# A change to a kernel

A Trainium2 kernel in Tile. Each change is traced through the code before it is run; then its result is given, and at the end why.

## The inputs

From the reference program:

~~~python
D_MODEL = 1024
BATCH = 1
SEQ = 256
DEPTH = 2
N_MIXERS = 4
HEAD_DIM = 64
N_HEADS_GROUP = D_MODEL // (N_MIXERS * HEAD_DIM)
GROUP_WIDTH = N_HEADS_GROUP * HEAD_DIM
MIX_WIDTH = N_MIXERS * GROUP_WIDTH
Q_BLK = 128
GRID_W = 64
NA_ROWS = 8
NA_COLS = 16
DIFF_QK_DIM = HEAD_DIM // 2
DIL_PATTERNS = ((128, 1), (512, 4), (2048, 16))
MLA_Q_RANK = D_MODEL // 4
MLA_KV_RANK = D_MODEL // 8
MLA_NOPE = HEAD_DIM
MLA_ROPE = HEAD_DIM // 2
MLA_V = HEAD_DIM
ROPE_THETA = 10000.0
T5_BUCKETS = 32
T5_MAX_DIST = 1024
T5_HEADS = 2 * N_HEADS_GROUP
D_FF = ((8 * D_MODEL + 3 * 256 - 1) // (3 * 256)) * 256
IN_WIDTH = 9 * GROUP_WIDTH + MLA_Q_RANK + MLA_KV_RANK + MLA_ROPE
EPS = 1e-6
SB_HEADS = D_MODEL // HEAD_DIM
SW_Q_HEADS = D_MODEL // HEAD_DIM
SW_KV_HEADS = max(1, SW_Q_HEADS // 8)
SW_GROUP = SW_Q_HEADS // SW_KV_HEADS
SW_IN = (SW_Q_HEADS + 2 * SW_KV_HEADS) * HEAD_DIM
WINDOW = 128
BLOCK = 128
ROPE_THETA_2 = 500000.0
ROT_DIM = HEAD_DIM // 4
N_MIXERS_2 = 2
def setup_inputs(seed=0):
    out = dict(first_inputs(seed))
    for name, value in second_inputs(seed + 1).items():
        if name != "x":
            out[name + "_2"] = value
    return out
def setup_inputs(seed=0):
    import zlib
    import numpy as np
    out = dict(_drawn_inputs(seed))
    spreads = {}
    factors = {'na_rpb': 3.742,
     'mla_q_norm': 8.0,
     'mla_kv_norm': 5.839,
     'norm_gains_2': 2.668,
     'sw_q_gain_2': 8.0,
     'sw_k_gain_2': 8.0,
     'sw_sinks_2': 125.171}
    for name, (base, spread) in spreads.items():
        noise = np.random.default_rng([zlib.crc32(name.encode()), seed]).standard_normal(out[name].shape)
        drawn = base * np.exp(spread * noise) if base else spread * noise
        out[name] = __import__('jax').numpy.asarray(drawn.astype(out[name].dtype))
    for name, factor in factors.items():
        out[name] = (out[name] * factor).astype(out[name].dtype)
    return out
~~~

## The kernel

This version passes the check below. Parts that the changes do not touch are left out, as marked.

~~~python
import math
from contextlib import ExitStack
import numpy as np
import concourse.bass as bass
import concourse.tile as tile
from concourse import mybir
from concourse._compat import with_exitstack
F32 = mybir.dt.float32
F32R = mybir.dt.float32r
BF16 = mybir.dt.bfloat16
I32 = mybir.dt.int32
AF = mybir.ActivationFunctionType
ALU = mybir.AluOpType
PSUM = bass.MemoryType.PSUM
D = 1024
S = 256
DEPTH = 2
NF = 22
DFF = NF * 128
EPS = 1e-6
NEG = -1e30
STAGES = 99
UNITS_PER_CHUNK = 2
def weight_units():
    units = []
    def add(key, name, idx, k0, nk, c0, nc):
        units.append((key, name, idx, k0, nk, c0, nc))
    def ffn(tag, gate, up, down):
        def dn(f):
            add((tag, "d", f), down[0], down[1], f, 1, 0, D)
# ... lines 31 to 42 left out
    def qkv(tag, name, idx, qc, kc, vc, parts="vqk"):
        for part in parts:
            if part == "v":
                for j in range(2):
                    add((tag, "v", j), name, idx, 4 * j, 4, vc, 256)
            else:
                c = qc if part == "q" else kc
                for j in range(2):
                    add((tag, part, j), name, idx, 0, 8, c + 128 * j, 128)
    for l in range(DEPTH):
        for j in range(4):
            add((("low", l), j), "w_in", (l,), 2 * j, 2, 2304, 416)
        for m, parts in ((1, "v"), (None, ""), (1, "qk"), (0, "vqk"), (2, "vqk")):
            if m is None:
                add((("uq", l), 0), "w_uq", (l,), 0, 2, 0, 384)
                add((("ukv", l), 0), "w_ukv", (l,), 0, 1, 0, 512)
            else:
                b = 768 * m
                qkv(("mix", l, m), "w_in", (l,), b, b + 256, b + 512, parts)
# ... lines 62 to 64 left out
    for i in range(DEPTH):
        n = "ffn_w_gate_up_2"
        ffn(("ffn2", i, 0), (n, (i, 0), 0), (n, (i, 0), DFF), ("ffn_w_down_2", (i, 0)))
        if i == 0:
            for g, parts in ((0, "v"), (1, "v"), (0, "qk"), (1, "qk"), (2, "vqk"), (3, "vqk")):
                qkv(("sb", g), "sb_w_in_2", (0,), 256 * g, D + 256 * g, 2 * D + 256 * g, parts)
            for k in range(8):
                add((("sbo",), k), "sb_w_out_2", (0,), k, 1, 0, D)
        else:
            for g in (4, 0, 1, 2, 3):
                for j in range(2):
# ... lines 76 to 80 left out
C_ID = 0
C_NA = C_ID + 128
C_SW = C_NA + 64
C_NU = C_SW + 384
C_RQ = C_NU + 128
C_RK = C_RQ + 64
C_IF = C_RK + 64
C_END = C_IF + 8
C_SB = C_END
C_LC = C_SB + 384
C_ALL = C_LC + 384
R_QG = 0
R_KG = 64
R_SI = 128
R_LA = 144
R_MQ = R_LA + 256
R_MK = R_MQ + 512
R_SU = R_MK + 256
R_END = R_SU + 128
# ... lines 100 to 127 left out
def t5_buckets():
    rel = np.arange(-255, 256)
    n = np.abs(rel)
    large = 8 + (np.log(np.maximum(n, 1) / 8) / math.log(128) * 8).astype(np.int64)
    return np.where(rel > 0, 16, 0) + np.where(n < 8, n, np.minimum(large, 15))
def two_pi_parts():
    parts, rest = [], 2 * math.pi
    for _ in range(4):
        m, e = math.frexp(rest)
        part = math.ldexp(math.floor(m * 256), e - 8)
        parts.append(part)
        rest -= part
    parts.append(float(np.float32(rest)))
    return parts
@with_exitstack
def kernel_body(ctx: ExitStack, tc: tile.TileContext, x_in, wst, gains, rows, pos, rpb, t5, cst_in, out):
    nc = tc.nc
    PE, ACT, DVE, POOL = nc.tensor, nc.scalar, nc.vector, nc.gpsimd
    pc = ctx.enter_context(tc.tile_pool(name="const", bufs=1))
    wk = ctx.enter_context(tc.tile_pool(name="work", bufs=2))
    pp = ctx.enter_context(tc.tile_pool(name="psum", bufs=4, space=PSUM))
    units = weight_units()
    chunks = []
    at = 0
    slot = []
# ... lines 153 to 161 left out
    raw = {}
    split = {}
    done = {"load": 0, "split": 0}
    held = [False]
    RAW_BUFS, W_BUFS, LIVE = 3, 7, 6
    def load_chunk(c):
        off, n = chunks[c]
        t = wk.tile([128, n], F32, name="raw", tag="raw", bufs=RAW_BUFS)
        nc.sync.dma_start(out=t, in_=wst[off:off + 128 * n].rearrange("(p n) -> p n", p=128))
        raw[c] = t
    def loads_to(c):
        while done["load"] <= min(c, len(chunks) - 1):
            load_chunk(done["load"])
            done["load"] += 1
    def split_piece(n, engine):
        ch, o, w = slot[n]
        loads_to(ch + RAW_BUFS - 1)
        hi = wk.tile([128, w], F32R, name="wh", tag="wh", bufs=W_BUFS)
        lo = wk.tile([128, w], F32R, name="wl", tag="wl", bufs=W_BUFS)
        src = raw[ch][:, o:o + w]
        ACT.activation(out=hi, in_=src, func=AF.Copy)
        engine.tensor_tensor(out=lo, in0=src, in1=hi.bitcast(F32), op=ALU.subtract)
        split[n] = (hi, lo)
        if n + 1 == len(slot) or slot[n + 1][0] != ch:
            del raw[ch]
    def ahead(n, engine=None):
        while done["split"] <= min(n, len(units) - 1):
            split_piece(done["split"], engine or DVE)
            done["split"] += 1
    def unit(key):
        n = index[key]
        ahead(n)
        return split[n]
    def pump(live=None, engine=None):
        while not held[0] and len(split) < (live or LIVE) and done["split"] < len(units):
            ahead(done["split"], engine)
    def free(key):
        del split[index[key]]
        pump()
    cst = pc.tile([128, C_END], F32, name="cst")
    row = pc.tile([128, R_END], F32, name="row")
    x = pc.tile([128, 2, D], F32, name="x")
    hh = pc.tile([128, 2, 8, 128], F32R, name="hh")
    hl = pc.tile([128, 2, 8, 128], F32R, name="hl")
    ident = cst[:, C_ID:C_ID + 128]
    zero = pc.tile([128, 1], F32, name="zero")
    mhalf = pc.tile([128, 8], F32, name="mhalf")
    maskb = pc.tile([128, 384], BF16, name="maskb")
    identb = pc.tile([128, 128], BF16, name="identb")
    bias_d = pc.tile([128, 4, 384], F32, name="bias_d")
    bias_c = pc.tile([128, 4, 384], F32, name="bias_c")
    lam = pc.tile([128, 2], F32, name="lam")
    rope = pc.tile([128, 2, 2, 8], F32, name="rope")
    def small(w, name):
        return wk.tile([128, w], F32, name=name, tag=name, bufs=3)
    def gbank(name):
        return pp.tile([128, 512], F32, name=name, tag="g", bufs=4)
    def dbank(name):
        return pp.tile([128, 512], F32, name=name, tag="d", bufs=4)
    def bc(ap, shape):
        return ap.to_broadcast(shape)
    def rsqrt_guess(v, w, div):
        h, y = small(8, "rh")[:, :w], small(8, "ry")[:, :w]
        POOL.tensor_tensor(out=y, in0=v, in1=mhalf[:, :w], op=ALU.pow)
        DVE.tensor_scalar(out=h, in0=v, scalar1=-0.5, scalar2=None, op0=ALU.mult)
        return y, h, div
    def rsqrt_step(y, h, div, w):
        t, z = small(8, "rt")[:, :w], small(8, "rz")[:, :w]
        f = div ** 0.5
        if w == 1:
            DVE.scalar_tensor_tensor(out=t, in0=y, scalar=h, in1=y, op0=ALU.mult, op1=ALU.mult)
        else:
            DVE.tensor_tensor(out=t, in0=y, in1=y, op=ALU.mult)
            DVE.tensor_tensor(out=t, in0=t, in1=h, op=ALU.mult)
        DVE.tensor_scalar(out=t, in0=t, scalar1=f, scalar2=1.5 * f, op0=ALU.mult, op1=ALU.add)
        DVE.tensor_tensor(out=z, in0=t, in1=y, op=ALU.mult)
        return z
    def rsqrt(v, w, div):
        return rsqrt_step(*rsqrt_guess(v, w, div), w)
    gain_t = {}
    gain_n = [0]
    def gains_to(n):
        while gain_n[0] <= min(n, 10):
            t = wk.tile([128, D], F32, name="gb", tag="gb", bufs=2)
            nc.sync.dma_start(out=t, in_=gains[gain_n[0]:gain_n[0] + 1, :].broadcast_to([128, D]))
            gain_t[gain_n[0]] = t
            gain_n[0] += 1
    def x_rstd(i):
        ss = small(2, "ss")
        for j in range(2):
            jk = wk.tile([128, 512], F32, name="junk", tag="t", bufs=3)
            ACT.activation(out=jk, in_=x[:, i, j * 512:(j + 1) * 512], func=AF.Square, accum_out=ss[:, j:j + 1])
        v = small(1, "sv")
        DVE.tensor_scalar(out=v, in0=ss[:, 0:1], scalar1=ss[:, 1:2], scalar2=EPS * D, op0=ALU.add, op1=ALU.add)
        return rsqrt(v, 1, D)
    xns = {}
    def norm_pre(n, i):
        r = x_rstd(i)
        for j in range(2):
            xn = wk.tile([128, 512], F32, name="xn", tag="p", bufs=3)
            sl = slice(j * 512, (j + 1) * 512)
            DVE.scalar_tensor_tensor(out=xn, in0=x[:, i, sl], scalar=r, in1=gain_t[n][:, sl], op0=ALU.mult, op1=ALU.mult)
            xns[i, j] = xn
        if i == 1:
            del gain_t[n]
            gains_to(n + 2)
    def norm_post(i):
        for j in range(2):
            xn = xns.pop((i, j))
            ps = gbank("tp")
            for k in range(4):
                PE.transpose(ps[:, k * 128:(k + 1) * 128], xn[:, k * 128:(k + 1) * 128], ident)
            hilo(ps, hh[:, i, 4 * j:4 * j + 4, :].rearrange("p k t -> p (k t)"),
                 hl[:, i, 4 * j:4 * j + 4, :].rearrange("p k t -> p (k t)"))
    def finish(i, banks, scale, nxt):
        for j in range(2):
            residual(i, j, banks[i][j], scale)
        if nxt == 4:
# ... lines 280 to 283 left out
            nxt = 5
        if nxt is not None:
            norm_pre(nxt, i)
        else:
            for j in range(2):
                sl = slice(j * 512, (j + 1) * 512)
                nc.sync.dma_start(out=out[0, i * 128:(i + 1) * 128, sl], in_=x[:, i, sl])
    def residual(i, j, ps, scale=None):
        sl = slice(j * 512, (j + 1) * 512)
        if scale is None:
            DVE.tensor_tensor(out=x[:, i, sl], in0=ps, in1=x[:, i, sl], op=ALU.add)
        else:
            DVE.scalar_tensor_tensor(out=x[:, i, sl], in0=ps, scalar=scale, in1=x[:, i, sl], op0=ALU.mult, op1=ALU.add)
    def mm3(ps, lh, ll, rh, rl, first, last):
        PE.matmul(ps, lhsT=lh, rhs=rh, start=first, stop=False)
        PE.matmul(ps, lhsT=ll, rhs=rh, start=False, stop=False)
        PE.matmul(ps, lhsT=lh, rhs=rl, start=False, stop=last)
    def gemm_a(key, ps):
        wh, wl = unit(key)
        for k in range(8):
            sl = slice(k * 128, (k + 1) * 128)
            mm3(ps, wh[:, sl], wl[:, sl], hh[:, :, k, :], hl[:, :, k, :], k == 0, k == 7)
            if k == 3:
                yield
        free(key)
        yield
    def gemm_b(keys, outs, n, nk, tiles=(0, 1)):
        for i in tiles:
            for u, key in enumerate(keys):
                wh, wl = unit(key)
                for kk in range(nk):
                    k = u * nk + kk
                    sl = slice(kk * n, (kk + 1) * n)
                    mm3(outs[i], hh[:, i, k, :], hl[:, i, k, :], wh[:, sl], wl[:, sl], k == 0, k == 7)
                if i == 1:
                    free(key)
                yield
    def rows_product(key, ah, al, banks, i, first=False, last=False, halves=(0, 1)):
        wh, wl = unit(key)
        tk = slice(i * 128, (i + 1) * 128)
        for j in halves:
            sl = slice(j * 512, (j + 1) * 512)
            mm3(banks[i][j], ah[:, tk], al[:, tk], wh[:, sl], wl[:, sl], first, last)
        if i == 1 and 1 in halves:
            free(key)
    SKEW = 5
    def rows_steps(keys, acts, scale, nxt):
        banks = [[dbank("o") for _ in range(2)] for _ in range(2)]
        n = len(keys)
        def ready(c):
            while acts(c) is None:
                yield "wait"
# ... lines 336 to 346 left out
        held[0] = True
# ... lines 348 to 351 left out
        held[0] = False
        pump(W_BUFS, POOL)
        held[0] = True
        for c in range(n - SKEW + 1, n - 2):
            rows_product(keys[c], *acts(c), banks, 1)
            if c == n - SKEW + 1:
                held[0] = False
                pump(W_BUFS, POOL)
                held[0] = True
        rows_product(keys[n - 2], *acts(n - 2), banks, 1, halves=(0,))
        rows_product(keys[n - 1], *acts(n - 1), banks, 1, last=True, halves=(0,))
        if nxt is not None:
            norm_post(0)
        rows_product(keys[n - 2], *acts(n - 2), banks, 1, halves=(1,))
        rows_product(keys[n - 1], *acts(n - 1), banks, 1, last=True, halves=(1,))
        finish(1, banks, scale, nxt)
        held[0] = False
        pump()
    def hilo(src, hi, lo):
        ACT.activation(out=hi, in_=src, func=AF.Copy)
        DVE.tensor_tensor(out=lo, in0=src, in1=hi.bitcast(F32), op=ALU.subtract)
    def act_tiles():
        return (wk.tile([128, 256], F32R, name="ah", tag="ah", bufs=8),
                wk.tile([128, 256], F32R, name="al", tag="al", bufs=8))
    def drain(gen):
        for _ in gen:
            pass
    def ffn(tag, scale, nxt):
        if tag == ("ffn", 0):
            load_hank(1)
        acts = {}
        heads = [gbank("gu") for _ in range(2)]
# ... lines 384 to 390 left out
        for i in range(2):
            sg = wk.tile([128, 256], F32, name="sg", tag="sg", bufs=2)
# ... lines 393 to 397 left out
        def steps(n):
            for _ in range(n):
                next(down, None)
        for f in range(2, NF):
            ps = gbank("gu")
            drain(gemm_a((tag, "g", f), ps[:, 0:256]))
            if f == 2:
                pt = gbank("aT")
                for i in range(2):
                    for g in range(2):
                        PE.transpose(pt[:, g * 256 + i * 128:g * 256 + (i + 1) * 128], sgs[i][:, g * 128:(g + 1) * 128], ident)
                for g in range(2):
                    acts[g] = act_tiles()
                    hilo(pt[:, g * 256:(g + 1) * 256], *acts[g])
            if f == 3:
                steps(2)
            if f == 12 and tag == ("ffn", 0):
                na_bias(1)
            drain(gemm_a((tag, "u", f), ps[:, 256:512]))
            sg = wk.tile([128, 256], F32, name="sg", tag="sg", bufs=2)
            ACT.activation(out=sg, in_=ps[:, 0:256], func=AF.Silu)
            DVE.tensor_tensor(out=sg, in0=ps[:, 256:512], in1=sg, op=ALU.mult)
            acts[f] = act_tiles()
            hilo(sg, *acts[f])
            if 3 <= f < NF - 1:
                steps(2)
                acts.pop(f - 4, None)
        drain(down)
    def pipeline(tasks, fill, rate, lag=1):
        n = len(tasks)
        fill.rate = rate
        for t in range(n + 2 * lag):
            if t < n:
                tasks[t][0]()
            fill()
            if 0 <= t - 2 * lag < n:
                tasks[t - 2 * lag][2]()
            fill()
            if 0 <= t - lag < n:
                tasks[t - lag][1]()
            fill()
    class Filler:
        def __init__(self, gen):
            self.gen = gen
            self.seen = set()
            self.credit = 0.0
            self.rate = 1.0
        def step(self):
            v = next(self.gen, "end")
            if v == "end":
                return None
            if v is not None:
                self.seen.add(v)
            return v != "wait"
        def __call__(self, n=None):
            self.credit = min(self.credit + (self.rate if n is None else n), 3.0)
            while self.credit >= 1.0:
                self.credit -= 1.0
                if not self.step():
                    break
        def until(self, mark):
            while mark not in self.seen:
                assert self.step() is not None, mark
    def softmax_rows(ps, widths, t, mn, p, sm, bias, start=None):
        for b, (sl, bb) in enumerate(zip(widths, bias)):
            DVE.tensor_tensor_reduce(out=t[:, sl], in0=ps[:, sl], in1=bb, scale=-1.0,
                                     scalar=1e30 if start is None else start,
                                     op0=ALU.add, op1=ALU.min, accum_out=mn[:, b:b + 1])
            ACT.activation(out=p[:, sl], in_=t[:, sl], func=AF.Exp, scale=-1.0, bias=mn[:, b:b + 1],
                           accum_out=sm[:, b:b + 1])
    HALVES = (slice(0, 256), slice(256, 512))
    def transposed_p(p, n):
        ps = gbank("pT")
        return ps
    na_t, hanks = {}, {}
    def load_hank(l):
        hanks[l] = []
        for h in range(4):
            t = wk.tile([128, 6, 64], F32, name="hank", tag="qk", bufs=6)
            for rl in range(2):
                nc.sync.dma_start(out=t[rl * 64:(rl + 1) * 64],
                                  in_=bass.AP(rpb.tensor, rpb.offset + ((l * 4 + h) * 15 + 5 - rl) * 127,
                                              [[1, 64], [127, 6], [1, 64]]))
            hanks[l].append(t)
    def na_bias(l):
        na_t[l] = []
        for h in range(4):
            t = wk.tile([128, 6, 64], F32, name="na", tag="na", bufs=4)
            DVE.tensor_tensor(out=t, in0=hanks[l][h][:, :, ::-1],
                              in1=cst[:, C_NA:C_NA + 64].unsqueeze(1).to_broadcast([128, 6, 64]), op=ALU.add)
            na_t[l].append(t)
    def first_attention(l, nxt):
        marks = {}
        vt, qt, kt = {}, {}, {}
        mix = {k: None for k in range(8)}
        def qkv_fill(m, scale):
            ps = dbank("v")
            yield from gemm_b([(("mix", l, m), "v", j) for j in range(2)], [ps[:, 0:256], ps[:, 256:512]], 256, 4)
            t = wk.tile([128, 2, 256], F32, name="v", tag="v", bufs=3)
            ACT.activation(out=t.rearrange("p a b -> p (a b)"), in_=ps, func=AF.Copy)
            vt[m] = t
            for part, store in (("q", qt), ("k", kt)):
                ps = dbank(part)
                for j in range(2):
                    yield from gemm_a((("mix", l, m), part, j), ps[:, j * 256:(j + 1) * 256])
                t = wk.tile([128, 2, 256], F32, name="qk", tag="qk", bufs=6)
                ACT.activation(out=t.rearrange("p a b -> p (a b)"), in_=ps, func=AF.Copy,
                               scale=scale if part == "q" else 1.0)
                store[m] = t
            yield ("qkv", m)
        def out_fill():
            while mix[2] is None:
                yield "wait"
            order = (6, 7, 2, 3, 0, 1, 4, 5)
            yield from rows_steps([(("wo", l), k) for k in order], lambda c: mix[order[c]], None, nxt)
            yield "out"
        def all_fill():
            yield from qkv_fill(1, 32.0 ** -0.5)
            yield from qkv_fill(0, 0.125)
            yield from qkv_fill(2, 0.125)
            yield from out_fill()
        fill = Filler(all_fill())
        lows = [(("low", l), j) for j in range(4)]
        cqh = wk.tile([128, 2, 3, 128], F32R, name="cqh", tag="cqh", bufs=1)
        cql = wk.tile([128, 2, 3, 128], F32R, name="cql", tag="cql", bufs=1)
        kcat, qcat, v3 = [], [], wk.tile([128, 2, 256], F32, name="v", tag="v", bufs=3)
        def low(i):
            ps = dbank("low")
            for u, key in enumerate(lows):
                wh, wl = unit(key)
                for kk in range(2):
                    k = 2 * u + kk
                    sl = slice(kk * 416, (kk + 1) * 416)
                    mm3(ps[:, 0:416], hh[:, i, k, :], hl[:, i, k, :], wh[:, sl], wl[:, sl], k == 0, k == 7)
                if i == 1:
                    free(key)
            ss = small(2, "ss")
            jk = wk.tile([128, 512], F32, name="junk", tag="t", bufs=3)
            ACT.activation(out=jk[:, 0:256], in_=ps[:, 0:256], func=AF.Square, accum_out=ss[:, 0:1])
            ACT.activation(out=jk[:, 256:384], in_=ps[:, 256:384], func=AF.Square, accum_out=ss[:, 1:2])
            v = small(2, "sw")
            DVE.tensor_scalar(out=v[:, 0:1], in0=ss[:, 0:1], scalar1=EPS * 256, scalar2=None, op0=ALU.add)
            DVE.tensor_scalar(out=v[:, 1:2], in0=ss[:, 1:2], scalar1=2.0, scalar2=EPS * 256, op0=ALU.mult, op1=ALU.add)
            r = rsqrt(v, 2, 256)
            c = wk.tile([128, 384], F32, name="cqn", tag="p", bufs=3)
            DVE.scalar_tensor_tensor(out=c[:, 0:256], in0=ps[:, 0:256], scalar=r[:, 0:1],
                                     in1=row[:, R_MQ + 256 * l:R_MQ + 256 * (l + 1)], op0=ALU.mult, op1=ALU.mult)
            DVE.scalar_tensor_tensor(out=c[:, 256:384], in0=ps[:, 256:384], scalar=r[:, 1:2],
                                     in1=row[:, R_MK + 128 * l:R_MK + 128 * (l + 1)], op0=ALU.mult, op1=ALU.mult)
            kc = wk.tile([128, 4, 96], F32, name="kcat", tag="cat", bufs=4)
            t = wk.tile([128, 2, 2, 16], F32, name="rt", tag="rt2", bufs=1)
# ... lines 549 to 552 left out
            def four(ap):
                return ap.unsqueeze(1).to_broadcast([128, 4, 16])
            POOL.tensor_tensor(out=kc[:, :, 64:80], in0=four(t[:, 0, 0, :]), in1=four(t[:, 1, 1, :]), op=ALU.subtract)
            POOL.tensor_tensor(out=kc[:, :, 80:96], in0=four(t[:, 0, 1, :]), in1=four(t[:, 1, 0, :]), op=ALU.add)
            kcat.append(kc)
            return c
        def low_t(i, c):
            ps = gbank("tp")
            for k in range(3):
                PE.transpose(ps[:, k * 128:(k + 1) * 128], c[:, k * 128:(k + 1) * 128], ident)
            hilo(ps[:, 0:384], cqh[:, i].rearrange("p k t -> p (k t)"), cql[:, i].rearrange("p k t -> p (k t)"))
        def up(i):
# ... lines 565 to 576 left out
            qc = wk.tile([128, 4, 96], F32, name="qcat", tag="cat", bufs=4)
            ACT.activation(out=qc[:, :, 0:64], in_=q3[:, :, 0:64], func=AF.Copy, scale=96.0 ** -0.5)
            t = wk.tile([128, 2, 4, 2, 16], F32, name="rtq", tag="rtq", bufs=1)
            for j in range(2):
                cs = cst[:, C_RQ + 32 * i + 16 * j:C_RQ + 32 * i + 16 * j + 16]
                cs = cs.unsqueeze(1).unsqueeze(1).to_broadcast([128, 4, 2, 16])
                DVE.tensor_tensor(out=t[:, j], in0=q3[:, :, 64:96].rearrange("p h (a b) -> p h a b", a=2), in1=cs, op=ALU.mult)
            POOL.tensor_tensor(out=qc[:, :, 64:80], in0=t[:, 0, :, 0, :], in1=t[:, 1, :, 1, :], op=ALU.subtract)
            POOL.tensor_tensor(out=qc[:, :, 80:96], in0=t[:, 0, :, 1, :], in1=t[:, 1, :, 0, :], op=ALU.add)
            k3 = p2.rearrange("p (h d) -> p h d", h=4)
            ACT.activation(out=kcat[i][:, :, 0:64], in_=k3[:, :, 0:64], func=AF.Copy)
            DVE.tensor_copy(out=v3[:, i].rearrange("p (h d) -> p h d", h=4), in_=k3[:, :, 64:128])
            qcat.append(qc)
        def cat_t(cat, store, hp):
            ps = gbank("tp")
            for h in range(2):
                for i in range(2):
                    o = (2 * h + i) * 128
                    PE.transpose(ps[0:96, o:o + 128], cat[i][:, 2 * hp + h, :], ident)
            t = wk.tile([128, 2, 256], F32, name="qk", tag="qk", bufs=6)
            ACT.activation(out=t[0:96].rearrange("p a b -> p (a b)"), in_=ps[0:96, :], func=AF.Copy)
            store[3, hp] = t
        c0 = low(0)
        fill(2)
        norm_post(1)
        pump()
        c1 = low(1)
        low_t(0, c0)
        fill(2)
        up(0)
        low_t(1, c1)
        fill(2)
        up(1)
        if l == 0:
            prepare_more()
        fill(3)
        for hp in range(2):
            cat_t(qcat, qt, hp)
            cat_t(kcat, kt, hp)
            fill(1)
        vt[3] = v3
        state = {}
        def scores(m, h, c=None):
            ps = gbank("s")
            for i in range(2):
                if m == 3:
                    q, k, pr = qt[3, h // 2][:, h % 2], kt[3, h // 2][:, h % 2], slice(0, 96)
                elif c is None:
                    q, k, pr = qt[m][:, h // 2], kt[m][:, h // 2], slice((h % 2) * 64, (h % 2) * 64 + 64)
                else:
                    o = (h % 2) * 64 + 32 * c
                    q, k, pr = qt[m][:, h // 2], kt[m][:, h // 2], slice(o, o + 32)
                PE.matmul(ps[:, i * 256:(i + 1) * 256], lhsT=q[pr, i * 128:(i + 1) * 128], rhs=k[pr, :], start=True, stop=True)
            p = wk.tile([128, 512], F32, name="p", tag="p", bufs=3)
            mn, sm, rc = small(2, "mn"), small(2, "sm"), small(2, "rc")
            if m == 3:
                DVE.tensor_reduce(out=mn, in_=ps.rearrange("p (a b) -> p a b", a=2), axis=mybir.AxisListType.X, op=ALU.max)
                DVE.tensor_scalar(out=mn, in0=mn, scalar1=-1.0, scalar2=None, op0=ALU.mult)
                for i in range(2):
                    ACT.activation(out=p[:, HALVES[i]], in_=ps[:, HALVES[i]], func=AF.Exp, bias=mn[:, i:i + 1],
                                   accum_out=sm[:, i:i + 1])
            else:
                t = wk.tile([128, 512], F32, name="t", tag="t", bufs=3)
                if m == 0:
                    ps4 = ps.rearrange("p (i a b) -> p i a b", i=2, a=4)
                    bias = [na_t[l][h][:, 2 - 2 * i:6 - 2 * i].rearrange("p a b -> p (a b)") for i in range(2)]
                else:
                    bt = bias_d if m == 1 else bias_c
                    bias = [bt[:, h, 128 - 128 * i:384 - 128 * i] for i in range(2)]
                softmax_rows(ps, HALVES, t, mn, p, sm, bias)
            DVE.reciprocal(out=rc, in_=sm)
            return p, rc
        def transposes(p, name):
            ps = gbank(name)
            for kk in range(2):
                for i in range(2):
                    o = (kk * 2 + i) * 128
                    PE.transpose(ps[:, o:o + 128], p[:, i * 256 + kk * 128:i * 256 + kk * 128 + 128], ident)
            pt = wk.tile([128, 512], F32, name="pt", tag="pt", bufs=2)
            ACT.activation(out=pt, in_=ps, func=AF.Copy)
            return pt
        def plain_head(m, h):
            base = {3: 6, 0: 0, 2: 4}[m]
            def s1():
                if m != 3:
                    fill.until(("qkv", m))
                p, rc = scores(m, h)
                for i in range(2):
                    DVE.tensor_scalar(out=p[:, HALVES[i]], in0=p[:, HALVES[i]], scalar1=rc[:, i:i + 1], scalar2=None, op0=ALU.mult)
                state[m, h] = p
            def s2():
                state[m, h] = transposes(state[m, h], "pT")
            def s3():
                pt = state.pop((m, h))
                if h % 2 == 0:
                    state[m, "o"] = gbank("o")
                ps = state[m, "o"]
                o = (h % 2) * 64
                for kk in range(2):
                    PE.matmul(ps[o:o + 64, 0:256], lhsT=vt[m][:, kk, h * 64:(h + 1) * 64], rhs=pt[:, kk * 256:(kk + 1) * 256],
                              start=kk == 0, stop=kk == 1)
                if h % 2 == 1:
                    a = act_tiles()
                    hilo(ps[:, 0:256], *a)
                    mix[base + h // 2] = a
            return s1, s2, s3
        def diff_head(h):
            def s1():
                fill.until(("qkv", 1))
                p0, r0 = scores(1, h, 0)
                for i in range(2):
                    DVE.tensor_scalar(out=p0[:, HALVES[i]], in0=p0[:, HALVES[i]], scalar1=r0[:, i:i + 1], scalar2=None, op0=ALU.mult)
                fill()
                p1, r1 = scores(1, h, 1)
                DVE.tensor_scalar(out=r1, in0=r1, scalar1=lam[:, l:l + 1], scalar2=-1.0, op0=ALU.mult, op1=ALU.mult)
                for i in range(2):
                    DVE.scalar_tensor_tensor(out=p0[:, HALVES[i]], in0=p1[:, HALVES[i]], scalar=r1[:, i:i + 1],
                                             in1=p0[:, HALVES[i]], op0=ALU.mult, op1=ALU.add)
                state[1, h] = p0
            def s2():
                state[1, h] = transposes(state[1, h], "pT")
            def s3():
                pt = state.pop((1, h))
                if h == 0:
                    state[1, "o"] = dbank("o1")
                ps = state[1, "o"]
                for i in range(2):
                    for kk in range(2):
                        PE.matmul(ps[:, i * 256 + h * 64:i * 256 + (h + 1) * 64],
                                  lhsT=pt[:, (kk * 2 + i) * 128:(kk * 2 + i + 1) * 128],
                                  rhs=vt[1][:, kk, h * 64:(h + 1) * 64], start=kk == 0, stop=kk == 1)
                if h == 3:
                    sq = wk.tile([128, 512], F32, name="sq", tag="t", bufs=3)
                    ACT.activation(out=sq, in_=ps, func=AF.Square)
                    ss = small(8, "ss8")
                    DVE.tensor_reduce(out=ss, in_=sq.rearrange("p (a d) -> p a d", d=64), axis=mybir.AxisListType.X, op=ALU.add)
                    DVE.tensor_scalar(out=ss, in0=ss, scalar1=EPS * 64, scalar2=None, op0=ALU.add)
                    r = rsqrt(ss, 8, 64)
                    on = wk.tile([128, 512], F32, name="on", tag="p", bufs=3)
                    on3 = on.rearrange("p (a d) -> p a d", d=64)
                    DVE.tensor_tensor(out=on3, in0=ps.rearrange("p (a d) -> p a d", d=64),
                                      in1=r.unsqueeze(2).to_broadcast([128, 8, 64]), op=ALU.mult)
                    POOL.tensor_tensor(out=on3, in0=on3, in1=row[:, R_SU + 64 * l:R_SU + 64 * (l + 1)].unsqueeze(1).to_broadcast([128, 8, 64]),
                                       op=ALU.mult)
                    state[1, "on"] = on
            return s1, s2, s3
        def diff_out():
            on = state.pop((1, "on"))
            ps = gbank("oT")
            for j in range(2):
                for i in range(2):
                    PE.transpose(ps[:, (j * 2 + i) * 128:(j * 2 + i + 1) * 128], on[:, i * 256 + j * 128:i * 256 + j * 128 + 128], ident)
            for j in range(2):
                a = act_tiles()
                hilo(ps[:, j * 256:(j + 1) * 256], *a)
                mix[2 + j] = a
        def nothing():
            pass
# ... lines 735 to 738 left out
        def s3b():
            s3()
            diff_out()
# ... lines 742 to 745 left out
    def stick(nxt):
# ... lines 747 to 749 left out
        def values(groups):
            ps = {g: dbank("v") for g in groups}
            for i in range(2):
                for g in groups:
                    yield from gemm_b([(("sb", g), "v", j) for j in range(2)], {i: ps[g][:, 256 * i:256 * i + 256]}, 256, 4, (i,))
                yield f"tile{i}"
            for g in groups:
                t = wk.tile([128, 2, 256], F32, name="v", tag="v", bufs=3)
                ACT.activation(out=t.rearrange("p a b -> p (a b)"), in_=ps[g], func=AF.Copy)
                vt[g] = t
        def group(g):
            if g not in vt:
                yield from values((g,))
            for part, store in (("q", qt), ("k", kt)):
                ps = dbank(part)
                for j in range(2):
                    yield from gemm_a((("sb", g), part, j), ps[:, j * 256:(j + 1) * 256])
                t = wk.tile([128, 2, 256], F32, name="qk", tag="qk", bufs=6)
                ACT.activation(out=t.rearrange("p a b -> p (a b)"), in_=ps, func=AF.Copy,
                               scale=0.125 if part == "q" else 1.0)
                store[g] = t
            yield ("qkv", g)
        def out_fill():
            yield from rows_steps([(("sbo",), k) for k in range(8)], lambda c: mix[c], None, nxt)
            yield "out"
        def all_fill():
            yield from values((0, 1))
            for g in range(4):
                yield from group(g)
            yield from out_fill()
# ... lines 780 to 784 left out
        def head(n):
# ... lines 786 to 788 left out
            def s1():
                fill.until(("qkv", g))
                q, k = qt[g][:, h // 2], kt[g][:, h // 2]
                ps = gbank("z")
                PE.matmul(ps[:, 0:384], lhsT=identb, rhs=maskb, start=True, stop=False)
                PE.matmul(ps[:, 0:256], lhsT=k[pr, 0:128], rhs=q[pr, :], start=False, stop=False)
                PE.matmul(ps[:, 256:384], lhsT=k[pr, 128:256], rhs=q[pr, 128:256], start=False, stop=True)
                a = wk.tile([128, 384], F32, name="az", tag="t", bufs=3)
                ACT.activation(out=a, in_=ps[:, 0:384], func=AF.Abs)
                ACT.activation(out=a, in_=a, func=AF.Exp, scale=-1.0)
                ACT.activation(out=a, in_=a, func=AF.Ln, bias=1.0)
                sp = wk.tile([128, 384], F32, name="sp", tag="p", bufs=3)
                DVE.scalar_tensor_tensor(out=sp, in0=ps[:, 0:384], scalar=0.0, in1=a, op0=ALU.max, op1=ALU.add)
                state[n] = (ps, sp)
            def s2():
                ps, sp = state[n]
                nu, no = cst[:, C_NU:C_NU + 128], cst[:, C_NU:C_NU + 1].to_broadcast([128, 128])
                PE.matmul(ps[:, 0:256], lhsT=nu, rhs=sp[:, 0:256], start=False, stop=False, skip_group_check=True)
                PE.matmul(ps[:, 128:256], lhsT=no, rhs=sp[:, 256:384], start=False, stop=False, skip_group_check=True)
                PE.matmul(ps[:, 256:384], lhsT=nu, rhs=sp[:, 256:384], start=False, stop=True, skip_group_check=True)
                w = wk.tile([128, 384], F32, name="w", tag="pt", bufs=2)
                ACT.activation(out=w, in_=ps[:, 0:384], func=AF.Exp)
                state[n] = w
            def s3():
                w = state.pop(n)
                if h % 2 == 0:
                    state["o"] = gbank("o")
                ps = state["o"]
                PE.matmul(ps[pr, 0:256], lhsT=vt[g][:, 0, h * 64:(h + 1) * 64], rhs=w[:, 0:256], start=True, stop=False)
                PE.matmul(ps[pr, 128:256], lhsT=vt[g][:, 1, h * 64:(h + 1) * 64], rhs=w[:, 256:384], start=False, stop=True)
                if h % 2 == 1:
                    a = act_tiles()
                    hilo(ps[:, 0:256], *a)
                    mix[n // 2] = a
# ... lines 823 to 825 left out
    def window(nxt):
# ... lines 827 to 830 left out
        def squares(ps, heads):
            n = 2 * heads
            sq = wk.tile([128, 2, heads, 64], F32, name="sq", tag="t", bufs=3)
            ACT.activation(out=sq, in_=ps, func=AF.Square)
            ss = small(8, "ss8")[:, 0:n]
            DVE.tensor_reduce(out=ss, in_=sq.rearrange("p i h d -> p (i h) d"), axis=mybir.AxisListType.X, op=ALU.add)
            DVE.tensor_scalar(out=ss, in0=ss, scalar1=EPS * 64, scalar2=None, op0=ALU.add)
            return rsqrt_guess(ss, n, 64)
        def normed(ps, heads, gcol, guess):
            n = 2 * heads
            r = rsqrt_step(*guess, n)
            y = wk.tile([128, 2, heads, 64], F32, name="qn", tag="p", bufs=3)
            for i in range(2):
                DVE.tensor_tensor(out=y[:, i], in0=ps[:, i], in1=r[:, i * heads:(i + 1) * heads].unsqueeze(2).to_broadcast([128, heads, 64]), op=ALU.mult)
            y3 = y.rearrange("p i h d -> p (i h) d")
            POOL.tensor_tensor(out=y3, in0=y3, in1=row[:, gcol:gcol + 64].unsqueeze(1).to_broadcast([128, n, 64]), op=ALU.mult)
            for i in range(2):
                y16 = y[:, i, :, 0:16].rearrange("p h (a b) -> p h a b", a=2)
                t = wk.tile([128, 2, heads, 2, 8], F32, name="rts", tag="rtq", bufs=1)
                for j in range(2):
                    POOL.tensor_tensor(out=t[:, j], in0=y16, in1=rope[:, i, j].unsqueeze(1).unsqueeze(1).to_broadcast([128, heads, 2, 8]), op=ALU.mult)
                POOL.tensor_tensor(out=y[:, i, :, 0:8], in0=t[:, 0, :, 0, :], in1=t[:, 1, :, 1, :], op=ALU.subtract)
                POOL.tensor_tensor(out=y[:, i, :, 8:16], in0=t[:, 0, :, 1, :], in1=t[:, 1, :, 0, :], op=ALU.add)
            return y
        def transposed(y):
            ps = gbank("tp")
            for j in range(2):
                for i in range(2):
                    PE.transpose(ps[:, (j * 2 + i) * 128:(j * 2 + i + 1) * 128],
                                 y[:, i, 2 * j:2 * j + 2, :].rearrange("p h d -> p (h d)"), ident)
            t = wk.tile([128, 2, 256], F32, name="qk", tag="qk", bufs=6)
            ACT.activation(out=t.rearrange("p a b -> p (a b)"), in_=ps, func=AF.Copy)
            return t
        def kv_done(ps, guess):
            ps3 = ps.rearrange("p (i c) -> p i c", i=2)
            y = normed(ps3[:, :, 0:128].rearrange("p i (h d) -> p i h d", h=2), 2, R_KG, guess)
            k4 = wk.tile([128, 2, 4, 64], F32, name="k4", tag="p", bufs=3)
            POOL.tensor_copy(out=k4.rearrange("p i (h c) d -> p (i h) c d", c=2),
                             in_=y.rearrange("p i h d -> p (i h) d").unsqueeze(2).to_broadcast([128, 4, 2, 64]))
            kT.append(k4)
        def in_fill():
            pend = None
            for g in (4, 0, 1, 2, 3):
                ps = dbank("qkv")
                keys = [(("sw", g), j) for j in range(2)]
                for n, _ in enumerate(gemm_b(keys, [ps[:, 0:256], ps[:, 256:512]], 256, 4)):
                    if n == 1 and pend is not None:
                        pend()
                        pend = None
                        yield ("q", g - 1)
                    elif n == 1 and g == 4:
                        yield "tile0"
                    else:
                        yield
                ps3 = ps.rearrange("p (i c) -> p i c", i=2)
                if g == 4:
                    v = wk.tile([128, 2, 128], F32, name="v", tag="v", bufs=3)
# ... lines 888 to 890 left out
                    pend = lambda ps=ps, guess=guess: kv_done(ps, guess)
                else:
                    ps4 = ps.rearrange("p (i h d) -> p i h d", i=2, h=4)
                    guess = squares(ps4, 4)
                    def pend(g=g, ps4=ps4, guess=guess):
                        qn[g] = normed(ps4, 4, R_QG, guess)
# ... lines 897 to 900 left out
        def all_fill():
            yield from in_fill()
            yield
            yield from rows_steps([(("swo",), k) for k in range(8)], lambda c: mix[c], None, nxt)
            yield "out"
        def q_ready(g):
            if g < 4 and g not in qT:
                fill.until(("q", g))
                qT[g] = transposed(qn.pop(g))
        fill = Filler(all_fill())
        fill.until("tile0")
        norm_post(1)
        pump()
        fill.until(("q", 1))
        kT[0] = transposed(kT[0])
        q_ready(0)
        state = {}
        WID = (slice(0, 256), slice(256, 384))
        def head(n):
            g, h = divmod(n, 4)
            o = (h % 2) * 64
            pr = slice(o, o + 64)
            kv = n // 8
            def s1():
                q_ready(g)
                q, k = qT[g][:, h // 2], kT[0][:, kv]
                ps = gbank("s")
                PE.matmul(ps[:, 0:256], lhsT=q[pr, 128:256], rhs=k[pr, :], start=True, stop=True)
                PE.matmul(ps[:, 256:384], lhsT=q[pr, 0:128], rhs=k[pr, 0:128], start=True, stop=True)
                t = wk.tile([128, 384], F32, name="t", tag="t", bufs=3)
                p = wk.tile([128, 384], F32, name="p", tag="p", bufs=3)
                mn, sm, rc, es = small(2, "mn"), small(2, "sm"), small(2, "rc"), small(2, "es")
                softmax_rows(ps, WID, t, mn, p, sm, [cst[:, C_SW:C_SW + 256], cst[:, C_SW + 256:C_SW + 384]],
                             start=nsink[:, n:n + 1])
                ACT.activation(out=es, in_=mn, func=AF.Exp, bias=row[:, R_SI + n:R_SI + n + 1])
                DVE.tensor_tensor(out=sm, in0=sm, in1=es, op=ALU.add)
                DVE.reciprocal(out=rc, in_=sm)
                for b in range(2):
                    DVE.tensor_scalar(out=p[:, WID[b]], in0=p[:, WID[b]], scalar1=rc[:, b:b + 1], scalar2=None, op0=ALU.mult)
                state[n] = p
                if h == 3:
                    q_ready(g + 1)
            def s2():
                p = state[n]
                ps = gbank("pT")
                for c, src in enumerate((256, 0, 128)):
                    PE.transpose(ps[:, c * 128:(c + 1) * 128], p[:, src:src + 128], ident)
                pt = wk.tile([128, 384], F32, name="pt", tag="pt", bufs=2)
                ACT.activation(out=pt, in_=ps[:, 0:384], func=AF.Copy)
                state[n] = pt
            def s3():
                pt = state.pop(n)
                if h % 2 == 0:
                    state["o"] = gbank("o")
                ps = state["o"]
                v = vv[0]
                PE.matmul(ps[pr, 0:256], lhsT=v[:, 0, kv * 64:kv * 64 + 64], rhs=pt[:, 0:256], start=True, stop=False)
                PE.matmul(ps[pr, 128:256], lhsT=v[:, 1, kv * 64:kv * 64 + 64], rhs=pt[:, 256:384], start=False, stop=True)
                if h % 2 == 1:
                    a = act_tiles()
                    hilo(ps[:, 0:256], *a)
                    mix[n // 2] = a
            return s1, s2, s3
        pipeline([head(n) for n in range(16)], fill, 0.4, 2)
        fill.until("out")
    nsink = pc.tile([128, 16], F32, name="nsink")
    def load_t5():
        tiles = []
        for h in range(8):
            t = wk.tile([128, 384], F32, name="hank", tag="qk", bufs=6)
            nc.sync.dma_start(out=t, in_=bass.AP(t5.tensor, t5.offset + h * 511, [[1, 128], [1, 384]]))
            tiles.append(t)
        return tiles
    def prepare():
        DVE.memset(mhalf, -0.5)
        DVE.memset(zero, 0.0)
        nc.sync.dma_start(out=x[:, 0], in_=x_in[0, 0:128, :])
        gains_to(0)
        nc.sync.dma_start(out=cst, in_=cst_in[:, 0:C_END])
        loads_to(0)
        nc.sync.dma_start(out=x[:, 1], in_=x_in[0, 128:256, :])
        loads_to(2)
        norm_pre(0, 0)
        ahead(1)
        norm_post(0)
        norm_pre(0, 1)
        ahead(5)
        nc.sync.dma_start(out=row, in_=rows.broadcast_to([128, R_END]))
        load_hank(0)
    def prepare_more():
        na_bias(0)
        tiles = load_t5()
        pi = pc.tile([128, 2], I32, name="pi")
        nc.sync.dma_start(out=pi, in_=pos)
        extra = []
        for c in (C_LC, C_SB):
            t = wk.tile([128, 384], F32, name="extra", tag="t", bufs=3)
            nc.sync.dma_start(out=t, in_=cst_in[:, c:c + 384])
            extra.append(t)
        for h in range(4):
            DVE.tensor_tensor(out=bias_d[:, h], in0=tiles[h][:, ::-1], in1=zero.to_broadcast([128, 384]), op=ALU.add)
        for h in range(4):
            DVE.tensor_tensor(out=bias_c[:, h], in0=tiles[4 + h][:, ::-1], in1=extra[0], op=ALU.add)
        DVE.tensor_copy(out=maskb, in_=extra[1])
        DVE.tensor_copy(out=identb, in_=ident)
        DVE.tensor_scalar(out=nsink, in0=row[:, R_SI:R_SI + 16], scalar1=-1.0, scalar2=None, op0=ALU.mult)
        DVE.tensor_scalar(out=row[:, R_QG:R_QG + 64], in0=row[:, R_QG:R_QG + 64], scalar1=0.125, scalar2=None, op0=ALU.mult)
        for l in range(DEPTH):
            li = 0.8 - 0.6 * math.exp(-0.3 * l)
            v = row[:, R_LA + 128 * l:R_LA + 128 * (l + 1)].rearrange("p (a b d) -> p a b d", a=2, b=2)
            pr = pc.tile([128, 2, 32], F32, name=f"lp{l}")
            DVE.tensor_tensor(out=pr, in0=v[:, :, 0, :], in1=v[:, :, 1, :], op=ALU.mult)
            s2 = pc.tile([128, 2], F32, name=f"ls{l}")
            DVE.tensor_reduce(out=s2, in_=pr, axis=mybir.AxisListType.X, op=ALU.add)
            ACT.activation(out=s2, in_=s2, func=AF.Exp)
            DVE.tensor_tensor(out=lam[:, l:l + 1], in0=s2[:, 0:1], in1=s2[:, 1:2], op=ALU.subtract)
            DVE.tensor_scalar(out=lam[:, l:l + 1], in0=lam[:, l:l + 1], scalar1=li, scalar2=None, op0=ALU.add)
            sl = slice(R_SU + 64 * l, R_SU + 64 * (l + 1))
            DVE.tensor_scalar(out=row[:, sl], in0=row[:, sl], scalar1=1.0 - li, scalar2=None, op0=ALU.mult)
        pf = pc.tile([128, 2], F32, name="pf")
        DVE.tensor_copy(out=pf, in_=pi)
        ang = pc.tile([128, 2, 8], F32, name="ang")
        m = pc.tile([128, 2, 8], F32, name="angm")
        for i in range(2):
            DVE.tensor_scalar(out=ang[:, i], in0=cst[:, C_IF:C_IF + 8], scalar1=pf[:, i:i + 1], scalar2=None, op0=ALU.mult)
        magic = 1.5 * 2.0 ** 23
        for j, shift in ((0, 0.25), (1, 0.0)):
            DVE.tensor_scalar(out=m, in0=ang, scalar1=1.0 / (2 * math.pi), scalar2=shift, op0=ALU.mult, op1=ALU.add)
            DVE.tensor_scalar(out=m, in0=m, scalar1=magic, scalar2=None, op0=ALU.add)
            DVE.tensor_scalar(out=m, in0=m, scalar1=-magic, scalar2=-shift, op0=ALU.add, op1=ALU.add)
            a = pc.tile([128, 2, 8], F32, name=f"red{j}")
            for n, part in enumerate(two_pi_parts()):
                DVE.scalar_tensor_tensor(out=a, in0=m, scalar=-part, in1=ang if n == 0 else a, op0=ALU.mult, op1=ALU.add)
            pi32 = float(np.nextafter(np.float32(math.pi), np.float32(0)))
            DVE.tensor_scalar(out=a, in0=a, scalar1=pi32, scalar2=-pi32, op0=ALU.min, op1=ALU.max)
            ACT.activation(out=rope[:, :, j], in_=a, func=AF.Sin)
    with tc.manual_schedule():
        prepare()
        stages = []
        for l in range(DEPTH):
            stages.append((first_attention, (l,), 2 * l + 1))
            stages.append((ffn, (("ffn", l), None), 2 * l + 2))
        stages.append((ffn, (("ffn2", 0, 0), 0.5), 6))
        stages.append((stick, (), 7))
        stages.append((ffn, (("ffn2", 0, 1), 0.5), 8))
        stages.append((ffn, (("ffn2", 1, 0), 0.5), 9))
        stages.append((window, (), 10))
        stages.append((ffn, (("ffn2", 1, 1), 0.5), None))
        for n, (f, args, nxt) in enumerate(stages[:STAGES]):
            f(*args, nxt if n + 1 < min(STAGES, len(stages)) else None)
def layout(inputs):
    a = {k: np.asarray(v) for k, v in inputs.items()}
    parts = []
    us = weight_units()
    for c0 in range(0, len(us), UNITS_PER_CHUNK):
        cols = []
        for _, name, idx, k0, nk, c, n in us[c0:c0 + UNITS_PER_CHUNK]:
            w = a[name][idx][k0 * 128:(k0 + nk) * 128, c:c + n]
            cols.append(w.reshape(nk, 128, n).transpose(1, 0, 2).reshape(128, nk * n))
        parts.append(np.concatenate(cols, axis=1).reshape(-1))
    gains = np.concatenate([
        a["attn_norm"][0:1], a["ffn_norm"][0:1], a["attn_norm"][1:2], a["ffn_norm"][1:2],
        a["final_norm"].reshape(1, D), a["norm_gains_2"].reshape(6, D)])
    rows = np.concatenate([a[k].reshape(-1) for k in (
        "sw_q_gain_2", "sw_k_gain_2", "sw_sinks_2", "diff_lambda", "mla_q_norm", "mla_kv_norm", "diff_subln")])
    return {
        "x": a["x"],
        "w": np.concatenate(parts),
        "gains": gains,
        "rows": rows.reshape(1, R_END),
        "pos": np.ascontiguousarray(a["positions_2"].reshape(2, 128).T),
# ... lines 1072 to 1075 left out
_OUTS = [((1, S, D), "float32")]
def kernel(**inputs):
# ... lines 1078 to 1083 left out
    for name, v in layout(inputs).items():
        arrays[f"in_{name}_dram"] = v
        args.append(nc.dram_tensor(f"in_{name}_dram", v.shape, _mybir.dt.from_np(v.dtype), kind="ExternalInput").ap())
    for i, (shape, dtype) in enumerate(_OUTS):
        dt = _mybir.dt.from_np(np.dtype(dtype))
        args.append(nc.dram_tensor(f"out_{i}_dram", shape, dt, kind="ExternalOutput").ap())
# ... lines 1090 to 1094 left out
~~~

## The check

Each version is built for the chip and then run in the instruction-level simulator with its race detector on. The run must end, and the outputs must be finite and agree with the reference within bounds. A version can fail by a data race, a semaphore race, a deadlock, NaN or inf, wrong values, a read of memory that it has not written, or a refusal by the build. The simulator fills memory that was never written with NaN and refuses most reads of bytes that still belong to an earlier tile. Tile gives a tile its slot at its first write; tiles of one tag take their slots in the order in which the code first writes them, while other ready work may be reordered; a deadlock over slots is found when the kernel is built.

## Change 1, to the kernel above

~~~diff
--- before.py
+++ after.py
@@ -475,7 +475,7 @@
         for h in range(4):
             t = wk.tile([128, 6, 64], F32, name="hank", tag="qk", bufs=6)
             for rl in range(2):
-                nc.sync.dma_start(out=t[rl * 64:(rl + 1) * 64],
+                POOL.dma_start(out=t[rl * 64:(rl + 1) * 64],
                                   in_=bass.AP(rpb.tensor, rpb.offset + ((l * 4 + h) * 15 + 5 - rl) * 127,
                                               [[1, 64], [127, 6], [1, 64]]))
             hanks[l].append(t)
@@ -660,6 +660,8 @@
             def s1():
                 if m != 3:
                     fill.until(("qkv", m))
+                if m == 0 and l not in na_t:
+                    na_bias(l)
                 p, rc = scores(m, h)
                 for i in range(2):
                     DVE.tensor_scalar(out=p[:, HALVES[i]], in0=p[:, HALVES[i]], scalar1=rc[:, i:i + 1], scalar2=None, op0=ALU.mult)
@@ -967,10 +969,13 @@
     def load_t5():
         tiles = []
         for h in range(8):
-            t = wk.tile([128, 384], F32, name="hank", tag="qk", bufs=6)
+            tag, bufs = ("qk", 6) if h < 6 else ("pt", 2)
+            t = wk.tile([128, 384], F32, name="hank", tag=tag, bufs=bufs)
             nc.sync.dma_start(out=t, in_=bass.AP(t5.tensor, t5.offset + h * 511, [[1, 128], [1, 384]]))
             tiles.append(t)
         return tiles
+    tiles, extra = [], []
+    pi = pc.tile([128, 2], I32, name="pi")
     def prepare():
         DVE.memset(mhalf, -0.5)
         DVE.memset(zero, 0.0)
@@ -986,22 +991,19 @@
         norm_pre(0, 1)
         ahead(5)
         nc.sync.dma_start(out=row, in_=rows.broadcast_to([128, R_END]))
-        load_hank(0)
-    def prepare_more():
-        na_bias(0)
-        tiles = load_t5()
-        pi = pc.tile([128, 2], I32, name="pi")
+        tiles.extend(load_t5())
         nc.sync.dma_start(out=pi, in_=pos)
-        extra = []
         for c in (C_LC, C_SB):
-            t = wk.tile([128, 384], F32, name="extra", tag="t", bufs=3)
+            t = wk.tile([128, 384], F32, name="extra", tag="na", bufs=4)
             nc.sync.dma_start(out=t, in_=cst_in[:, c:c + 384])
             extra.append(t)
+    def prepare_more():
         for h in range(4):
             DVE.tensor_tensor(out=bias_d[:, h], in0=tiles[h][:, ::-1], in1=zero.to_broadcast([128, 384]), op=ALU.add)
         for h in range(4):
             DVE.tensor_tensor(out=bias_c[:, h], in0=tiles[4 + h][:, ::-1], in1=extra[0], op=ALU.add)
         DVE.tensor_copy(out=maskb, in_=extra[1])
+        load_hank(0)
         DVE.tensor_copy(out=identb, in_=ident)
         DVE.tensor_scalar(out=nsink, in0=row[:, R_SI:R_SI + 16], scalar1=-1.0, scalar2=None, op0=ALU.mult)
         DVE.tensor_scalar(out=row[:, R_QG:R_QG + 64], in0=row[:, R_QG:R_QG + 64], scalar1=0.125, scalar2=None, op0=ALU.mult)
~~~

### Trace

**Step 1, the hunks in order.**
1. `load_hank`: the eight loads per layer move from `nc.sync` to `POOL`. The tag is still `qk` with 6 slots.
2. `plain_head.s1`: `na_bias(l)` is called when `m == 0` and `l not in na_t`. It reads `hanks[l]` (tag `qk`) and writes four tiles of tag `na`.
3. `load_t5`: tiles 0 to 5 stay in `qk`; tiles 6 and 7 go to `pt` (2 slots). `tiles`, `extra` and `pi` move to the outer scope.
4. `prepare` loses `load_hank(0)` and gains the t5 loads, the `pos` load and the two `extra` loads, now in tag `na` (4 slots).
5. `prepare_more` loses `na_bias(0)` and the loads. It gains `load_hank(0)` after the `maskb` copy.

**Step 2, the Pool DMA.** Is the operand legal from that queue? It is a plain F32 to F32 copy from DRAM to SBUF, with no transpose. The Trainium skill's DMA page limits transposes to the SP and ACT queues and lets GpSimd issue plain copies. Each half writes 64 partitions, at `t[0:64]` and `t[64:128]`. The source pattern is unchanged, with 64 by 6 by 64 elements. The page warns that two DMAs on one queue are not ordered, but these two write disjoint partitions, and Tile makes the reader wait for both. Closed.

**Step 3, sizes and tags in hunks 3 and 4.** A t5 tile is 384 × 4 = 1536 bytes. Slots of `pt` already hold `[128, 512]`, which is 2048 bytes. `extra` is 1536 bytes and a `na` tile is 6 × 64 × 4 = 1536. `pi` was already in the const pool. No slot grows.

**Step 4, who writes t5, `extra` and `pi` before their readers?** `prepare` runs before the stages, so `tiles` holds eight entries and `extra` two when `prepare_more` reads them. `extra[0]` is C_LC, added into `bias_c`; `extra[1]` is C_SB, copied to `maskb`. That is the same pairing as before. `pi` is loaded before `DVE.tensor_copy(out=pf, in_=pi)`. `nsink` and the edits of `row` stay after the `row` load. The first use of `pt` after t5 is `transposes` in the pipeline, after the `bias_c` reads that release both slots. Closed for values.

**Step 5, `na` slots.** `extra` takes two of four. Their last readers are in `prepare_more`, so when the four `na` tiles are written, two slots are free and two have been released by earlier DVE reads. No wait there points forward. For layer 1, `na_bias(1)` still runs at `f == 12` of the first ffn, so the new condition is false at `l == 1`. Closed.

**Step 6, `qk` slots up to `prepare_more`, by hand.** t5 tiles 0 to 5 fill all six. Does any filler need one before `prepare_more`? Three calls of `fill(2)` make six steps. `gemm_b` over two keys and two tiles yields four times, and q's first `gemm_a` yields twice. The `v` tile is written, but q's `qk` tile is not yet. In `prepare_more`, `bias_d` and `bias_c` read the six t5 tiles before `load_hank(0)` is reached. The hank tiles therefore take four released slots, and the Pool DMAs wait only on DVE work already behind them. Closed.

**Step 7, `qk` slots after `prepare_more`.** Live: hank 0 to 3, whose only reader is now `na_bias(0)` in a head of mixer 0. Next is `fill(3)`. Steps 7 and 8 are q's second `gemm_a`; step 9 writes q of mixer 1 as tile 5 and enters k. Then comes `hp = 0`:
- `cat_t(qcat, qt, 0)` writes tile 6 with `ACT.activation(out=t[0:96]...)`.
- `cat_t(kcat, kt, 0)` wants tile 7.

What can release a slot? q of mixer 1 is read by `scores(1, ...)`, and `qt[3, 0]` by `scores(3, ...)`, both later. A hank is released only by `na_bias(0)`. In the old order, `na_bias(0)` came first in `prepare_more`, so the hanks were gone by this point.

**Step 8, can `na_bias(0)` run while tile 7 waits?** Its own operands, hank and `cst`, are ready, so the data alone does not block it; its place on DVE matters. Tile 7's writer sits on ACT, and the Trainium skill calls ACT and DVE strict FIFO. In code order, before the first mixer-0 head reaches `na_bias`, `fill.until(("qkv", 0))` must finish k of mixer 1 and all of mixer 0's v, q and k. Each `gemm_a` ends in `free(key)` and `pump()`, which calls `split_piece`: `ACT.activation(out=hi...)`, then `engine.tensor_tensor(out=lo, in0=src, in1=hi.bitcast(F32)...)` on DVE. That ACT copy stands behind tile 7's writer, and that DVE subtract stands before `na_bias(0)`. The cycle is: tile 7 on ACT waits for hank 0's release; the release waits for `na_bias(0)` on DVE; that waits behind a DVE subtract; the subtract waits for the ACT copy behind tile 7.

**Step 9, does the task order matter?** The list of tasks is left out. With mixer 3 ahead of mixer 0, `scores(3, 0)` adds a second closure: its `DVE.tensor_reduce` reads a product of `kt[3, 0]`, which is tile 7 itself. With mixer 0 first, step 8's splits remain. Moreover, three more `cat_t` writes, k of mixer 1, and q and k of mixer 0 all want `qk` slots before `na_bias(0)` in the code.

**Step 10, is there an escape by reordering?** The body runs under `tc.manual_schedule()`, which points to each engine keeping its written order. Were DVE work free to move forward, `na_bias(0)` could pass the stalled subtract and release all four hanks. The printed lines do not settle that builder behaviour, so some doubt stays.

The old `load_t5` put eight tiles into six slots ahead of their readers. There the waiting writer was on the sync queue and the releasing reader on DVE, with nothing on DVE before that reader depending on the stalled queue. It is consistent with in-order engines and shows no reordering inside one.

**Step 11, weighing.** Values, sizes and operand rules close. The one fault is the hank tiles holding four of six `qk` slots across `cat_t`, with their reader behind work that needs the seventh tile. With engines in written order it is met on every schedule, and would be found as a slot cycle at build time. The forecast is a deadlock.

Verdict before the run: it deadlocks (chance of passing: 14 in 100).

### Result

The version deadlocked.

~~~text
DeadlockException: Deadlock detected!
Tile qk_618 (needed by I-619, InstActivation from kernel.py::597) is waiting for a slot of tag 'qk' (without tag= or offset=, a tile's tag is its name) of pool 'work' (bufs=6); all of that tag's slots are held by hank_504, hank_507, hank_510, hank_513, qk_591, qk_611.
Tile raw_771 (needed by I-772, InstDMACopy from kernel.py::170) is waiting for a slot of tag 'raw' (without tag= or offset=, a tile's tag is its name) of pool 'work' (bufs=3); all of that tag's slots are held by raw_459, raw_480, raw_632.
If the tiles on a line above must be live at the same time, raise bufs= for their tag or give some of them another tag.
  line 1092, in kernel: with _tile.TileContext(nc) as tc:
~~~

## Trying a fix

Steps 7 and 8 found it. `qk_618` is tile 7, written by ACT `I-619`; its six slots are held by `hank_504` to `hank_513`, `qk_591` (q of mixer 1) and `qk_611` (tile 6). `raw_771` is a follower. `na_bias(0)` must precede the `cat_t` writes in code.

~~~diff
--- before.py
+++ after.py
@@ -611,4 +611,6 @@
             prepare_more()
         fill(3)
+        if l not in na_t:
+            na_bias(l)
         for hp in range(2):
             cat_t(qcat, qt, hp)
@@ -661,6 +663,4 @@
                 if m != 3:
                     fill.until(("qkv", m))
-                if m == 0 and l not in na_t:
-                    na_bias(l)
                 p, rc = scores(m, h)
                 for i in range(2):
~~~

Four hanks plus q of mixer 1 take five slots; `na_bias(0)` then releases four before `cat_t` asks for any. Its DVE reads wait on the Pool DMAs, which wait only on earlier t5 reads. The two `extra` tiles are already read, so four `na` slots are available. Later `qk` order is the passing kernel's. No tag grows. The remaining risk is a fault of the Pool loads that the deadlock hid. Chance of passing: 92 in 100.

The patched version passed the check.

The run confirms that the patched order builds and agrees with the reference; it was not run on a chip. The patch cures the fault for the check and gives up only the delay of `na_bias(0)` into mixer 0's head. The end of `prepare_more` would also do. "must precede the `cat_t` writes" is too strong: tile 6 still has a slot. "wait only on earlier t5 reads" omits earlier Pool work in `up`.

## Why change 1 failed

The rule, from the message: a tile of a full tag waits until a holder is released, and the build refuses a cycle through such a wait. Here the other links are data and engine order: `na_bias(0)` stood on DVE behind work that needed ACT past the stalled write. Before the change, `na_bias(0)` opened `prepare_more`, so its DVE reads released the hanks before `fill(3)` and `cat_t` asked for slots. The patched version restores that protection after `fill(3)`, where four hanks and mixer 1's q hold five of six.

On a chip. The build stops while the instructions are being ordered, so no program exists and nothing reaches a chip.

The trace in hindsight. The forecast was right. Steps 7 and 8 decided it, and the message bears out their count.

Step 9's "three more `cat_t` writes" holds only if tile 7 is counted among them, since two `cat_t` writes follow it. Step 6's statement that the Pool DMAs "wait only on DVE work" omits the earlier work on the Pool queue; it does not change the result. Step 9 argued for either place of mixer 0 in the left-out task list. Step 10 rested on a guess about `tc.manual_schedule()`. The deadlock settles step 10's doubt for this build: no reordering freed the hanks. The trace named no second fault, and the patched version showed none.

To carry over. When a tile's last reader is moved later, count the slots of its tag over every first write between its load and that reader, and check whether the reader sits, on its engine, behind work that needs a stalled write.
